# A change to a kernel

A Trainium2 kernel in Tile. Each change is traced through the code before it is run; then its result is given, and at the end why.

## The inputs

From the reference program:

~~~python
D_MODEL = 1024
BATCH = 1
SEQ = 1024
DEPTH = 2
N_HEADS = 8
N_KV_HEADS = 2
HEAD_DIM = 64
ATTN_WIDTH = N_HEADS * HEAD_DIM
KV_WIDTH = N_KV_HEADS * HEAD_DIM
WINDOW = 128
ROT_DIM = HEAD_DIM // 4
ROPE_THETA = 500000.0
HGRN_HEADS = 4
HGRN_HEAD_DIM = 128
HGRN_WIDTH = HGRN_HEADS * HGRN_HEAD_DIM
CHUNK = 64
NORM_EPS = 1e-6
MASK_VALUE = -1e30
SPLITS = (ATTN_WIDTH, KV_WIDTH, KV_WIDTH, ATTN_WIDTH,
          HGRN_WIDTH, HGRN_WIDTH, HGRN_WIDTH, HGRN_WIDTH,
          D_MODEL, D_MODEL)
IN_WIDTH = 2 * ATTN_WIDTH + 2 * KV_WIDTH + 4 * HGRN_WIDTH + 2 * D_MODEL
kernel_name = 'hybrid_swa_sink_hgrn2_gated_merge'
_drawn_inputs = setup_inputs
def setup_inputs(seed: int = 0) -> dict:
    key = jax.random.key(seed)
    ks = jax.random.split(key, 12)
    f32 = jnp.float32
    x = jax.random.normal(ks[0], (BATCH, SEQ, D_MODEL), f32)
    offsets = jax.random.randint(ks[1], (BATCH, 1), 0, 1024, dtype=jnp.int32)
    positions = (jnp.arange(SEQ, dtype=jnp.int32)[None, :] + offsets).astype(jnp.int32)
    norm_w = 1.0 + 0.02 * jax.random.normal(ks[2], (DEPTH, D_MODEL), f32)
    w_in = jax.random.normal(ks[3], (DEPTH, D_MODEL, IN_WIDTH), f32) * D_MODEL ** -0.5
    attn_sinks = 0.5 * jax.random.normal(ks[4], (DEPTH, N_HEADS), f32)
    hgrn_norm_w = 1.0 + 0.02 * jax.random.normal(ks[5], (DEPTH, HGRN_HEAD_DIM), f32)
    w_up_attn = jax.random.normal(ks[6], (DEPTH, ATTN_WIDTH, D_MODEL), f32) * ATTN_WIDTH ** -0.5
    w_up_hgrn = jax.random.normal(ks[7], (DEPTH, HGRN_WIDTH, D_MODEL), f32) * HGRN_WIDTH ** -0.5
    w_out = jax.random.normal(ks[8], (DEPTH, D_MODEL, D_MODEL), f32) * D_MODEL ** -0.5
    lb_logits = 0.1 * jax.random.normal(ks[9], (DEPTH, HGRN_WIDTH), f32)
    final_norm_w = 1.0 + 0.02 * jax.random.normal(ks[10], (D_MODEL,), f32)
    return {'x': x, 'positions': positions, 'norm_w': norm_w, 'w_in': w_in,
            'attn_sinks': attn_sinks, 'hgrn_norm_w': hgrn_norm_w, 'w_up_attn': w_up_attn,
            'w_up_hgrn': w_up_hgrn, 'w_out': w_out, 'lb_logits': lb_logits,
            'final_norm_w': final_norm_w}
def setup_inputs(seed=0):
    import zlib
    import numpy as np
    out = dict(_drawn_inputs(seed))
    spreads = {}
    factors = {'norm_w': 4.126,
     'attn_sinks': 27.08,
     'hgrn_norm_w': 6.191,
     'lb_logits': 8.0,
     'final_norm_w': 8.545}
    for name, (base, spread) in spreads.items():
        noise = np.random.default_rng([zlib.crc32(name.encode()), seed]).standard_normal(out[name].shape)
        drawn = base * np.exp(spread * noise) if base else spread * noise
        out[name] = __import__('jax').numpy.asarray(drawn.astype(out[name].dtype))
    for name, factor in factors.items():
        out[name] = (out[name] * factor).astype(out[name].dtype)
    return out
~~~

## The kernel

This version passes the check below.

~~~python
import math
from contextlib import ExitStack
import numpy as np
import concourse.bass as bass
import concourse.tile as tile
from concourse import mybir
from concourse._compat import with_exitstack
F32 = mybir.dt.float32
F32R = mybir.dt.float32r
I32 = mybir.dt.int32
AF = mybir.ActivationFunctionType
ALU = mybir.AluOpType
AX = mybir.AxisListType
P = 128
T = 1024
D = 1024
DEPTH = 2
NB = T // P
KT = D // P
NH = 8
HD = 64
NHG = 4
EPS = 1e-6
THETA = 500000.0
HALF = 8
IN_W = 5376
OQ, OKV, OZ, OQH, OF, OI, OG, OGA, OGH = 0, 512, 768, 1280, 1792, 2304, 2816, 3328, 4352
NLOW = 5
NSLOT = 38
@with_exitstack
def trunk_kernel(ctx, tc, x, positions, norm_w, w_in, attn_sinks, hgrn_norm_w, w_up_attn,
                 w_up_hgrn, w_out, lb_logits, final_norm_w, c_ident, c_side, c_upper, c_diag, c_lev,
                 c_freq, out):
    nc = tc.nc
    V, S, G, PE = nc.vector, nc.scalar, nc.gpsimd, nc.tensor
    cp = ctx.enter_context(tc.tile_pool(name="cp", bufs=1))
    wp = ctx.enter_context(tc.tile_pool(name="wp", bufs=2))
    sp = ctx.enter_context(tc.tile_pool(name="sp", bufs=NSLOT))
    ap_ = ctx.enter_context(tc.tile_pool(name="ap", bufs=2))
    st = ctx.enter_context(tc.tile_pool(name="st", bufs=3))
    dp = ctx.enter_context(tc.tile_pool(name="dp", bufs=1, space=bass.MemoryType.DRAM))
    pj = ctx.enter_context(tc.tile_pool(name="pj", bufs=3, space=bass.MemoryType.PSUM))
    ps = ctx.enter_context(tc.tile_pool(name="ps", bufs=5, space=bass.MemoryType.PSUM))
    def slot(shape, name, dt=F32):
        return sp.tile(shape, dt, tag="slot", name=name)
    def bank(shape, name):
        return ps.tile(shape, F32, tag="bank", name=name)
    def bcast_row(row, nm):
        t = slot([P, D], nm)
        nc.sync.dma_start(t, row.rearrange("(o d) -> o d", o=1).broadcast_to([P, D]))
        return t
    junk = cp.tile([P, D], F32, name="junk")
    def load_x(b, L):
        xn = slot([P, D], f"x_{L}_{b}")
        nc.sync.dma_start(xn, (x[0] if L == 0 else xd)[b * P:(b + 1) * P])
        return xn
    def load_chunk(w, c0, nm, k=KT, wide=False):
        raw = slot([P, k, P], f"wr_{nm}") if wide else wp.tile([P, k, P], F32, tag="wraw", name=f"wr_{nm}")
        nc.sync.dma_start(raw, w[:, c0:c0 + P].rearrange("(k p) c -> p k c", p=P))
        return raw
    xns = [load_x(b, 0) for b in range(2)]
    wb = bcast_row(norm_w[0], "nw_0")
    ident = cp.tile([P, P], F32, name="ident")
    nc.sync.dma_start(ident, c_ident)
    qkv = [(OQ + j * P, HD ** -0.5) for j in range(4)]
    qkv = [(OKV, 1.0)] + qkv[:2] + [(OKV + P, 1.0)] + qkv[2:]
    raws = [load_chunk(w_in[0], qkv[j][0], f"a0_{j}", wide=j > 1) for j in range(4)]
    xns += [load_x(b, 0) for b in range(2, NB)]
    xd = dp.tile([T, D], F32, name="xd")
    def rsqrt(ssum, n, scale, nm):
        ms = st.tile([P, NB], F32, tag="ms", name=f"ms_{nm}")[:, :n]
        V.tensor_scalar(out=ms, in0=ssum, scalar1=scale, scalar2=EPS, op0=ALU.mult, op1=ALU.add)
        yi = st.tile([P, NB], I32, tag="yi", name=f"yi_{nm}")[:, :n]
        V.tensor_scalar(out=yi, in0=ms.bitcast(I32), scalar1=1, scalar2=None, op0=ALU.logical_shift_right)
        y = st.tile([P, NB], F32, tag="y", name=f"y_{nm}")[:, :n]
        V.tensor_scalar(out=y.bitcast(I32), in0=yi, scalar1=-1.0, scalar2=float(0x5F3759DF),
                        op0=ALU.mult, op1=ALU.add)
        t = st.tile([P, NB], F32, tag="yt", name=f"yt_{nm}")[:, :n]
        for _ in range(3):
            V.tensor_tensor(out=t, in0=y, in1=y, op=ALU.mult)
            V.scalar_tensor_tensor(out=t, in0=t, scalar=-0.5, in1=ms, op0=ALU.mult, op1=ALU.mult)
            V.scalar_tensor_tensor(out=y, in0=t, scalar=1.5, in1=y, op0=ALU.add, op1=ALU.mult)
        return y
    def split_w(raw, nm, shape):
        hi = wp.tile(shape, F32R, tag="whi", name=f"whi_{nm}")
        lo = wp.tile(shape, F32R, tag="wlo", name=f"wlo_{nm}")
        S.copy(hi, raw)
        V.tensor_tensor(out=lo, in0=raw, in1=hi.bitcast(F32), op=ALU.subtract)
        return hi, lo
    def chunk(w, c0, nm, k=KT):
        return split_w(load_chunk(w, c0, nm, k), nm, [P, k, P])
    def proj3(acc, terms):
        n = len(terms)
        for i, (lh, ll, rh, rl) in enumerate(terms):
            PE.matmul(acc, lhsT=ll, rhs=rh, start=i == 0, stop=False)
            PE.matmul(acc, lhsT=lh, rhs=rl, start=False, stop=False)
            PE.matmul(acc, lhsT=lh, rhs=rh, start=False, stop=i == n - 1)
    class HT:
        def __init__(self, nm):
            self.hi = [[slot([P, 2, 512], f"hh_{nm}_{a}_{j}", F32R) for j in range(KT // 2)] for a in range(2)]
            self.lo = [[slot([P, 2, 512], f"hl_{nm}_{a}_{j}", F32R) for j in range(KT // 2)] for a in range(2)]
        def half(self, a, k):
            return self.hi[a][k // 2][:, k % 2], self.lo[a][k // 2][:, k % 2]
        def block(self, b, k):
            a, o = b // 4, (b % 4) * P
            h, l = self.half(a, k)
            return h[:, o:o + P], l[:, o:o + P]
    def norm_scale(xs, wb, nm, pin=False):
        keep = tc.keep_in_program_order if pin else lambda ins: ins
        n = len(xs)
        ss = st.tile([P, NB], F32, tag="ss", name=f"ss_{nm}")[:, :n]
        for j in range(n):
            keep(S.activation(junk, xs[j], AF.Square, accum_out=ss[:, j:j + 1]))
        r = rsqrt(ss, n, 1.0 / D, nm)
        for j in range(n):
            keep(V.scalar_tensor_tensor(out=xs[j], in0=xs[j], scalar=r[:, j:j + 1], in1=wb, op0=ALU.mult,
                                        op1=ALU.mult))
            yield xs[j]
    def norm_blocks(xs, wb, hT, b0, nm):
        norm_turn(norm_scale(xs, wb, nm), hT, b0, nm)
    def norm_turn(ys, hT, b0, nm):
        for b, y in enumerate(ys, b0):
            a, o = b // 4, (b % 4) * P
            for g in range(2):
                tp = bank([P, 4, P], f"tp_{nm}_{b}_{g}")
                for j in range(4):
                    k = 4 * g + j
                    PE.transpose(tp[:, j], y[:, k * P:(k + 1) * P], ident)
                for j in range(2):
                    kp = 2 * g + j
                    hi = hT.hi[a][kp][:, :, o:o + P]
                    S.copy(hi, tp[:, 2 * j:2 * j + 2])
                    V.tensor_tensor(out=hT.lo[a][kp][:, :, o:o + P], in0=tp[:, 2 * j:2 * j + 2],
                                    in1=hi.bitcast(F32), op=ALU.subtract)
    def colsA(wh, wl, hT, nm, use, groups):
        for a, o, n in groups:
            acc = pj.tile([P, n], F32, tag="pj", name=f"pj_{nm}_{a}_{o}")
            terms = []
            for k in range(KT):
                h, l = hT.half(a, k)
                terms.append((wh[:, k], wl[:, k], h[:, o:o + n], l[:, o:o + n]))
            proj3(acc, terms)
            use(a, slice(o, o + n), slice(a * 512 + o, a * 512 + o + n), acc)
    H0, H1 = (0, 0, 512), (1, 0, 512)
    def projA(w, c0, hT, nm, use):
        wh, wl = chunk(w, c0, nm)
        colsA(wh, wl, hT, nm, use, [H0, H1])
    def split_slot(raw, nm, shape):
        hi = slot(shape, f"wh_{nm}", F32R)
        lo = slot(shape, f"wl_{nm}", F32R)
        S.copy(hi, raw)
        V.tensor_tensor(out=lo, in0=raw, in1=hi.bitcast(F32), op=ALU.subtract)
        return hi, lo
    def split_rows(w, c0, n, nm, first=0):
        g = 1024 // n
        res = {}
        for k in range(0, KT, g):
            raw = wp.tile([P, g, n], F32, tag="wraw", name=f"wr_{nm}_{k}")
            nc.sync.dma_start(raw, w[k * P:(k + g) * P, c0:c0 + n].rearrange("(k p) c -> p k c", p=P))
            hi, lo = (split_w if k < first else split_slot)(raw, f"{nm}_{k}", [P, g, n])
            for j in range(g):
                res[k + j] = (hi[:, j], lo[:, j])
        return res
    hT = HT("0")
    for L in range(DEPTH):
        wi = w_in[L]
        tr = []
        def a_chunk(j, w, groups):
            if len(tr) == j:
                tr.append(slot([P, T], f"tr_{L}_{j}"))
            def use(a, o, t, acc):
                S.activation(tr[j][:, t], acc, AF.Copy, scale=qkv[j][1])
            colsA(w[0], w[1], hT, f"a{L}_{j}", use, groups)
        if L == 0:
            hT = HT("0")
            norm_blocks(xns[0:2], wb, hT, 0, "n0_0")
            aw = [split_w(raws[j], f"a0_{j}", [P, KT, P]) for j in range(2)]
            aw += [split_slot(raws[j], f"a0_{j}", [P, KT, P]) for j in range(2, 4)]
            ys = list(norm_scale(xns[2:4], wb, "n0_2", True))
            for j in range(4):
                a_chunk(j, aw[j], [(0, 0, 256)])
            norm_turn(ys, hT, 2, "n0_2")
            ys = list(norm_scale(xns[4:6], wb, "n0_4", True))
            for j in range(4):
                a_chunk(j, aw[j], [(0, 256, 256)])
            norm_turn(ys, hT, 4, "n0_4")
            norm_blocks(xns[6:8], wb, hT, 6, "n0_6")
            for j in range(4):
                a_chunk(j, aw[j], [H1])
            done = 4
            side = cp.tile([P, 2, P], F32, name="side")
            nc.sync.dma_start(side, c_side)
            upper = cp.tile([P, P], I32, name="upper")
            nc.sync.dma_start(upper, c_upper)
            never = cp.tile([P, 1], F32, name="never")
            G.memset(never, -1e30)
            mdiag = cp.tile([P, 32], F32, name="mdiag")
            nc.sync.dma_start(mdiag, c_diag)
            mlev = cp.tile([P, NLOW, 32], I32, name="mlev")
            nc.sync.dma_start(mlev, c_lev)
            freq = cp.tile([P, HALF], F32, name="freq")
            nc.sync.dma_start(freq, c_freq)
            posi = cp.tile([P, NB], I32, name="posi")
            nc.sync.dma_start(posi, positions.rearrange("o (b p) -> p (o b)", p=P))
            sink = cp.tile([P, DEPTH, NH], F32, name="sink")
            nc.sync.dma_start(sink, attn_sinks.rearrange("(o l) h -> o l h", o=1).broadcast_to([P, DEPTH, NH]))
            hnw = cp.tile([P, DEPTH], F32, name="hnw")
            nc.sync.dma_start(hnw, hgrn_norm_w.rearrange("l p -> p l"))
            lbl = cp.tile([P, DEPTH, NHG], F32, name="lbl")
            nc.sync.dma_start(lbl, lb_logits.rearrange("l (h p) -> p l h", p=P))
            lbm = cp.tile([P, NHG], F32, name="lbm")
            tc.keep_in_program_order(V.tensor_tensor(out=lbm, in0=lbl[:, 0], in1=lbl[:, 1], op=ALU.max))
            lbe = cp.tile([P, DEPTH, NHG], F32, name="lbe")
            for l in range(DEPTH):
                V.tensor_tensor(out=lbe[:, l], in0=lbl[:, l], in1=lbm, op=ALU.subtract)
            S.activation(lbe, lbe, AF.Exp)
            lbs = cp.tile([P, NHG], F32, name="lbs")
            V.tensor_tensor(out=lbs, in0=lbe[:, 0], in1=lbe[:, 1], op=ALU.add)
            V.reciprocal(lbs, lbs)
            lsm = cp.tile([P, DEPTH, NHG], F32, name="lsm")
            for l in range(DEPTH):
                V.tensor_tensor(out=lsm[:, l], in0=lbe[:, l], in1=lbs, op=ALU.mult)
            lb = cp.tile([P, DEPTH, NHG], F32, name="lb")
            V.tensor_tensor(out=lb[:, 0], in0=lsm[:, 0], in1=lsm[:, 0], op=ALU.subtract)
            lbc = cp.tile([P, NHG], F32, name="lbc")
            V.tensor_tensor(out=lbc, in0=lsm[:, 0], in1=lsm[:, 1], op=ALU.add)
            V.tensor_tensor(out=lb[:, 1], in0=lbc, in1=lsm[:, 0], op=ALU.subtract)
            oml = cp.tile([P, DEPTH, NHG], F32, name="oml")
            V.tensor_scalar(out=oml, in0=lb, scalar1=-1.0, scalar2=1.0, op0=ALU.mult, op1=ALU.add)
            posf = cp.tile([P, NB], F32, name="posf")
            tc.keep_in_program_order(V.tensor_copy(posf, posi))
            ang = cp.tile([P, NB, HALF], F32, name="ang")
            for b in range(NB):
                V.tensor_scalar(out=ang[:, b], in0=freq, scalar1=posf[:, b:b + 1], scalar2=None, op0=ALU.mult)
            nrn = cp.tile([P, NB, HALF], F32, name="nrn")
            big = 1.5 * 2.0 ** 23
            V.tensor_scalar(out=nrn, in0=ang, scalar1=1.0 / (2.0 * math.pi), scalar2=None, op0=ALU.mult)
            V.tensor_scalar(out=nrn, in0=nrn, scalar1=big, scalar2=None, op0=ALU.add)
            V.tensor_scalar(out=nrn, in0=nrn, scalar1=-big, scalar2=None, op0=ALU.add)
            rest = 2.0 * math.pi
            for bits in (2, 8, 8, 24):
                if bits == 24:
                    c = float(np.float32(rest))
                else:
                    e = math.floor(math.log2(rest))
                    q = 2.0 ** (e - (7 if bits == 8 else 7))
                    c = math.floor(rest / q) * q
                V.scalar_tensor_tensor(out=ang, in0=nrn, scalar=-c, in1=ang, op0=ALU.mult, op1=ALU.add)
                rest -= c
            V.tensor_scalar(out=ang, in0=ang, scalar1=3.1415925, scalar2=-3.1415925, op0=ALU.min, op1=ALU.max)
            cosn = slot([P, NB, P], "cosn")
            G.memset(cosn, 1.0)
            sinn = slot([P, NB, P], "sinn")
            G.memset(sinn, 0.0)
            S.activation(sinn[:, :, HALF:2 * HALF], ang, AF.Sin)
            S.activation(nrn, ang, AF.Sin, scale=0.5)
            V.tensor_scalar(out=sinn[:, :, 0:HALF], in0=sinn[:, :, HALF:2 * HALF], scalar1=-1.0, scalar2=None,
                            op0=ALU.mult)
            V.tensor_copy(sinn[:, :, HD:HD + 2 * HALF], sinn[:, :, 0:2 * HALF])
            V.tensor_tensor(out=nrn, in0=nrn, in1=nrn, op=ALU.mult)
            for j in (0, HALF, HD, HD + HALF):
                V.tensor_scalar(out=cosn[:, :, j:j + HALF], in0=nrn, scalar1=-2.0, scalar2=1.0, op0=ALU.mult,
                                op1=ALU.add)
            cosT = cp.tile([P, T], F32, name="cosT")
            sinT = cp.tile([P, T], F32, name="sinT")
            for src, dst in ((cosn, cosT), (sinn, sinT)):
                for g in range(2):
                    tp = bank([P, 4, P], f"tt_{g}")
                    for j in range(4):
                        PE.transpose(tp[:, j], src[:, 4 * g + j], ident)
                    S.copy(dst[:, g * 512:(g + 1) * 512], tp.rearrange("p j t -> p (j t)"))
            other = [cp.tile([P, T], F32, name=f"other_{j}") for j in range(2)]
            for j in range(2):
                G.memset(other[j], 0.0)
            scT = cp.tile([P, NB, P], F32, name="scT")
            G.memset(scT, 0.0)
        else:
            aw = [chunk(wi, qkv[j][0], f"a{L}_{j}") for j in range(2)]
            for j in range(2):
                a_chunk(j, aw[j], [H0])
            norm_blocks(xnl, wb, hT, 4, f"n{L}_1")
            for j in range(2):
                a_chunk(j, aw[j], [H1])
            done = 2
        LO, HI = slice(0, HD), slice(HD, P)
        qs, ks = [], []
        others, vn = {}, slot([P, NB, P], f"vn_{L}")
        def partner(j):
            if j != 3:
                others[j] = other[(j - j // 3) % 2]
                for r in range(2):
                    for i in range(2):
                        o = r * HD + i * HALF
                        e = r * HD + (1 - i) * HALF
                        nc.sync.dma_start(others[j][o:o + HALF], tr[j][e:e + HALF])
                return
            for g in range(2):
                tp = bank([P, 4, P], f"tv_{L}_{g}")
                for i in range(4):
                    PE.transpose(tp[:, i], tr[3][:, (4 * g + i) * P:(4 * g + i + 1) * P], ident)
                S.copy(vn[:, 4 * g:4 * g + 4], tp)
        def stack(j):
            y, o = slot([P, T], f"y_{L}_{j}"), others[j]
            G.tensor_tensor(out=y, in0=tr[j], in1=cosT, op=ALU.mult)
            V.tensor_tensor(out=o, in0=o, in1=sinT, op=ALU.mult)
            V.tensor_tensor(out=y, in0=y, in1=o, op=ALU.add)
            if j == 0:
                for g, (own, far) in enumerate(((LO, HI), (HI, LO))):
                    ks.append([slot([P, T], f"ks_{L}_{g}_{r}", F32R) for r in range(2)])
                    hi, lo = ks[g][1 - g], ks[g][g]
                    S.copy(hi[own], y[own])
                    V.tensor_tensor(out=lo[own], in0=y[own], in1=hi[own].bitcast(F32), op=ALU.subtract)
                    nc.sync.dma_start(lo[far].bitcast(F32), hi[own].bitcast(F32))
                    nc.sync.dma_start(hi[far].bitcast(F32), lo[own].bitcast(F32))
            else:
                qs.append([slot([P, T], f"qs_{L}_{j}_{r}", F32R) for r in range(2)])
                ql = slot([P, T], f"ql_{L}_{j}", F32R)
                for q, own, far in ((qs[-1][0], LO, HI), (qs[-1][1], HI, LO)):
                    S.copy(q[own], y[own])
                    V.tensor_tensor(out=ql[own], in0=y[own], in1=q[own].bitcast(F32), op=ALU.subtract)
                    nc.sync.dma_start(q[far].bitcast(F32), ql[own].bitcast(F32))
        for j in ([0, 1, 3] if L == 0 else [0, 1]):
            partner(j)
        for j in range(done, 6):
            a_chunk(j, chunk(wi, qkv[j][0], f"a{L}_{j}"), [H0, H1])
            if L == 0 and j == 4:
                stack(0)
                stack(1)
                partner(2)
            elif L == 0:
                stack(2)
            elif j == 2:
                stack(0)
            elif j == 3:
                stack(1)
            elif j == 4:
                stack(2)
            else:
                stack(4)
            partner(j)
        zs = [[slot([P, 2, 512], f"z_{L}_{a}_{j}") for j in range(2)] for a in range(2)]
        zdone, adone = set(), [0, 0]
        probs = {}
        def z(j, w, a):
            def use(a, o, t, acc):
                n = adone[a] * P
                out = zs[a][j // 2][:, j % 2]
                if n:
                    S.activation(acc[:, :n], acc[:, :n], AF.Silu)
                    V.tensor_tensor(out=out[:, :n], in0=acc[:, :n], in1=out[:, :n], op=ALU.mult)
                if n < 512:
                    S.activation(out[:, n:], acc[:, n:], AF.Silu)
                zdone.add((j, a))
            colsA(w[0], w[1], hT, f"z{L}_{j}", use, [(a, 0, 512)])
        def scores(b):
            nm = f"{L}_{b}"
            f = 0 if b else 1
            mx = st.tile([P, NH], F32, tag="mx", name=f"mx_{nm}")
            sm = st.tile([P, NH], F32, tag="sm", name=f"sm_{nm}")
            es = st.tile([P, NH], F32, tag="es", name=f"es_{nm}")
            pr = slot([P, NH, P], f"pr_{nm}")
            qc = slice(b * P, (b + 1) * P)
            kc = slice((b - 1 + f) * P, (b + 1) * P)
            for g in range(2):
                scs = [bank([P, 2, 2, P], f"sc_{nm}_{g}_{r}") for r in range(2)]
                for i in range(2):
                    for r in range(2):
                        PE.matmul(scs[r][:, i, f:].rearrange("p t k -> p (t k)"), lhsT=qs[2 * g + i][r][:, qc],
                                  rhs=ks[g][r][:, kc], start=True, stop=False)
                    for r, own in enumerate((LO, HI)):
                        PE.matmul(scs[r][:, i, f:].rearrange("p t k -> p (t k)"), lhsT=qs[2 * g + i][r][own, qc],
                                  rhs=ks[g][1 - r][own, kc], start=False, stop=True)
                for r in range(2):
                    pv = pr[:, 4 * g:4 * g + 4].rearrange("p (i r) k -> p i r k", r=2)[:, :, r]
                    S.copy(pv, scs[r][:, :, 1])
                    V.copy_predicated(pv, upper.unsqueeze(1).broadcast_to([P, 2, P]),
                                      scs[r][:, :, 0] if b else never.unsqueeze(2).broadcast_to([P, 2, P]))
                V.tensor_reduce(out=mx[:, 4 * g:4 * g + 4], in_=pr[:, 4 * g:4 * g + 4], axis=AX.X, op=ALU.max)
            V.tensor_tensor(out=mx, in0=mx, in1=sink[:, L], op=ALU.max)
            V.tensor_tensor(out=es, in0=sink[:, L], in1=mx, op=ALU.subtract)
            V.tensor_scalar(out=mx, in0=mx, scalar1=-1.0, scalar2=None, op0=ALU.mult)
            S.activation(es, es, AF.Exp)
            for h in range(NH):
                S.activation(pr[:, h], pr[:, h], AF.Exp, bias=mx[:, h:h + 1], accum_out=sm[:, h:h + 1])
            V.tensor_tensor(out=sm, in0=sm, in1=es, op=ALU.add)
            V.reciprocal(sm, sm)
            V.tensor_tensor(out=pr, in0=pr, in1=sm.unsqueeze(2).broadcast_to([P, NH, P]), op=ALU.mult)
            probs[b] = pr
        def values(b):
            nm = f"{L}_{b}"
            pr = probs.pop(b)
            av = bank([P, 4, P], f"av_{nm}")
            for g in range(2):
                tp = bank([P, 2, 2, P], f"tp_{nm}_{g}")
                for j in range(4):
                    PE.transpose(tp[:, j % 2, j // 2], pr[:, 4 * g + j], ident)
                pT = slot([P, 2, 4, P], f"pT_{nm}_{g}")
                for pt in ([0, 1] if b else [1]):
                    V.tensor_tensor(out=pT[:, pt], in0=tp.rearrange("p r i q -> p (r i) q"),
                                    in1=side[:, pt].unsqueeze(1).broadcast_to([P, 4, P]), op=ALU.mult)
                for pt in ([0, 1] if b else [1]):
                    for r in range(2):
                        PE.matmul(av[r * HD:(r + 1) * HD, 2 * g:2 * g + 2].rearrange("p h q -> p (h q)"),
                                  lhsT=vn[:, b if pt else b - 1, g * HD:(g + 1) * HD],
                                  rhs=pT[:, pt, 2 * r:2 * r + 2].rearrange("p h q -> p (h q)"),
                                  start=pt == 0 or b == 0, stop=pt == 1)
            a, o = b // 4, (b % 4) * P
            for j in range(2):
                z = zs[a][j][:, :, o:o + P]
                n = [(2 * j + i, a) in zdone for i in range(2)]
                if n[0] == n[1]:
                    n = [n[0]]
                for i, have in enumerate(n):
                    c = slice(i, i + 1 if len(n) > 1 else 2)
                    if have:
                        V.tensor_tensor(out=z[:, c], in0=av[:, 2 * j:2 * j + 2][:, c], in1=z[:, c], op=ALU.mult)
                    else:
                        S.copy(z[:, c], av[:, 2 * j:2 * j + 2][:, c])
            adone[a] += 1
        for u in range(NB):
            if u % 2 == 0:
                zw = chunk(wi, OZ + u // 2 * P, f"z{L}_{u // 2}")
            z(u // 2, zw, u % 2)
            if u == 0:
                if L == 0:
                    stack(4)
                stack(5)
            if u > 2:
                values(u - 3)
            if u:
                scores(u - 1)
        def split_act(src, nm):
            res = []
            for a in range(2):
                row = []
                for j in range(2):
                    hi = slot([P, 2, 512], f"{nm}h_{a}_{j}", F32R)
                    lo = slot([P, 2, 512], f"{nm}l_{a}_{j}", F32R)
                    S.copy(hi, src[a][j])
                    V.tensor_tensor(out=lo, in0=src[a][j], in1=hi.bitcast(F32), op=ALU.subtract)
                    row.append((hi, lo))
                res.append(row)
            return res
        bt = [[None] * 2 for _ in range(2)]
        for h in range(NHG):
            nm = f"{L}_{h}"
            if h == NHG - 1:
                asp = split_act(zs, f"a{L}")
            f1 = slot([P, T], f"f1_{nm}")
            R = slot([P, T], f"R_{nm}")
            Q = slot([P, T], f"Q_{nm}")
            gs = slot([P, T], f"gs_{nm}")
            def use_f(a, o, t, acc):
                S.activation(f1[:, t], acc, AF.Sigmoid)
                S.activation(R[:, t], acc, AF.Sigmoid, scale=-1.0)
            def use_q(a, o, t, acc):
                S.activation(Q[:, t], acc, AF.Silu)
            def use_g(a, o, t, acc):
                S.activation(gs[:, t], acc, AF.Silu)
            projA(wi, OF + h * P, hT, f"f{nm}", use_f)
            if h:
                finish_head()
            if h == 0:
                values(NB - 3)
                scores(NB - 1)
            projA(wi, OQH + h * P, hT, f"qh{nm}", use_q)
            if h == 0:
                values(NB - 2)
                values(NB - 1)
                wis = split_rows(wi, OI, 512, f"i{L}")
                it = [slot([P, NB, P], f"i_{L}_{j}") for j in range(NHG)]
                for b in range(NB):
                    acc = pj.tile([P, 512], F32, tag="pj", name=f"pi_{L}_{b}")
                    proj3(acc, [hT.block(b, k) + wis[k] for k in range(KT)])
                    for j in range(NHG):
                        if j % 2:
                            S.copy(it[j][:, b], acc[:, j * P:(j + 1) * P])
                        else:
                            V.tensor_copy(it[j][:, b], acc[:, j * P:(j + 1) * P])
            V.tensor_scalar(out=f1, in0=f1, scalar1=oml[:, L, h:h + 1], scalar2=lb[:, L, h:h + 1],
                            op0=ALU.mult, op1=ALU.add)
            V.tensor_scalar(out=R, in0=R, scalar1=oml[:, L, h:h + 1], scalar2=None, op0=ALU.mult)
            def low(lv):
                for c in range(NB):
                    for q in range(4):
                        o = c * P + q * 32
                        PE.matmul(lv[q * 32:(q + 1) * 32, c], lhsT=R[:, o:o + 32], rhs=Q[:, o:o + 32],
                                  start=True, stop=True)
            tab = slot([P, T], f"tab_{nm}")
            F = f1
            off = 0
            def grow(hh):
                nonlocal F, off
                n = T // (2 * hh)
                Fv = F[:, 0:2 * n].rearrange("p (n j) -> p n j", j=2)
                Qv = Q.rearrange("p (n j e) -> p n j e", j=2, e=hh)
                Rv = R.rearrange("p (n j e) -> p n j e", j=2, e=hh)
                V.tensor_tensor(out=Qv[:, :, 1], in0=Qv[:, :, 1], in1=Fv[:, :, 0:1].broadcast_to([P, n, hh]),
                                op=ALU.mult)
                V.tensor_tensor(out=Rv[:, :, 0], in0=Rv[:, :, 0], in1=Fv[:, :, 1:2].broadcast_to([P, n, hh]),
                                op=ALU.mult)
                Fn = tab[:, off:off + n]
                V.tensor_tensor(out=Fn, in0=Fv[:, :, 0], in1=Fv[:, :, 1], op=ALU.mult)
                off += n
                F = Fn
            acc = ap_.tile([P, NB, 32], F32, tag="acc", name=f"acc_{nm}", bufs=1)
            lvs = bank([P, 2, NB, 32], f"lv_{nm}_0")
            low(lvs[:, 0])
            V.tensor_tensor(out=Q, in0=Q, in1=f1, op=ALU.mult)
            V.tensor_tensor(out=acc, in0=lvs[:, 0], in1=mdiag.unsqueeze(1).broadcast_to([P, NB, 32]), op=ALU.mult)
            for lv in range(NLOW):
                j = (lv + 1) % 2
                if j == 0:
                    lvs = bank([P, 2, NB, 32], f"lv_{nm}_{lv + 1}")
                low(lvs[:, j])
                V.copy_predicated(acc, mlev[:, lv].unsqueeze(1).broadcast_to([P, NB, 32]), lvs[:, j])
                grow(1 << lv)
            for q in range(4):
                G.tensor_copy(scT[q * 32:(q + 1) * 32, :, q * 32:(q + 1) * 32], acc[q * 32:(q + 1) * 32])
            l32 = bank([P, NB, 32], f"l32_{nm}")
            for c in range(NB):
                for q in (0, 2):
                    o = c * P + q * 32
                    PE.matmul(l32[q * 32:(q + 1) * 32, c], lhsT=R[:, o:o + 32], rhs=Q[:, o + 32:o + 64],
                              start=True, stop=True)
            for q in (0, 2):
                S.copy(scT[q * 32:(q + 1) * 32, :, (q + 1) * 32:(q + 2) * 32], l32[q * 32:(q + 1) * 32])
            grow(32)
            l64 = bank([P, NB, 64], f"l64_{nm}")
            for c in range(NB):
                o = c * P
                PE.matmul(l64[0:64, c], lhsT=R[:, o:o + 64], rhs=Q[:, o + 64:o + 128], start=True, stop=True)
            S.copy(scT[0:64, :, 64:128], l64[0:64])
            grow(64)
            kn = slot([P, NB, P], f"kn_{nm}")
            for g in range(2):
                tp = bank([P, 4, P], f"tn_{nm}_{g}")
                for j in range(4):
                    PE.transpose(tp[:, j], R[:, (4 * g + j) * P:(4 * g + j + 1) * P], ident)
                S.copy(kn[:, 4 * g:4 * g + 4], tp)
            SS = slot([P, NB, P], f"S_{nm}")
            for g in range(2):
                kv = bank([P, 4, P], f"kv_{nm}_{g}")
                n = 4 if g == 0 else 3
                for j in range(n):
                    c = 4 * g + j
                    PE.matmul(kv[:, j], lhsT=kn[:, c], rhs=it[h][:, c], start=True, stop=True)
                for j in range(n):
                    c = 4 * g + j
                    if c == 0:
                        V.tensor_copy(SS[:, 1], kv[:, 0])
                    else:
                        V.scalar_tensor_tensor(out=SS[:, c + 1], in0=SS[:, c], scalar=F[:, c:c + 1],
                                               in1=kv[:, j], op0=ALU.mult, op1=ALU.add)
            ot = slot([P, NB, P], f"o_{nm}")
            so = st.tile([P, NB], F32, tag="so", name=f"so_{nm}")
            pos_ = []
            for g in range(2):
                po = bank([P, 4, P], f"po_{nm}_{g}")
                for j in range(4):
                    c = 4 * g + j
                    PE.matmul(po[:, j], lhsT=scT[:, c], rhs=it[h][:, c], start=True, stop=c == 0)
                    if c:
                        PE.matmul(po[:, j], lhsT=Q[:, c * P:(c + 1) * P], rhs=SS[:, c], start=False, stop=True)
                S.copy(ot[:, 4 * g:4 * g + 4], po)
                sq = tab[:, 0:512].rearrange("p (j v) -> p j v", j=4)
                S.activation(sq, ot[:, 4 * g:4 * g + 4], AF.Square)
                V.tensor_reduce(out=so[:, 4 * g:4 * g + 4], in_=sq, axis=AX.X, op=ALU.add)
            ro = rsqrt(so, NB, 1.0 / P, f"o{nm}")
            V.tensor_tensor(out=ot, in0=ot, in1=ro.unsqueeze(2).broadcast_to([P, NB, P]), op=ALU.mult)
            projA(wi, OG + h * P, hT, f"g{nm}", use_g)
            def finish_head(h=h, nm=nm, ot=ot, gs=gs):
                for a in range(2):
                    if h % 2 == 0:
                        bt[a][h // 2] = slot([P, 2, 512], f"b_{L}_{a}_{h // 2}")
                    tp = bank([P, 4, P], f"tb_{nm}_{a}")
                    for j in range(4):
                        PE.transpose(tp[:, j], ot[:, 4 * a + j], ident)
                    V.scalar_tensor_tensor(out=bt[a][h // 2][:, h % 2], in0=tp.rearrange("p j q -> p (j q)"),
                                           scalar=hnw[:, L:L + 1], in1=gs[:, a * 512:(a + 1) * 512],
                                           op0=ALU.mult, op1=ALU.mult)
        def up_chunk(w, m, nm):
            raw = wp.tile([P, 4, 2 * P], F32, tag="wraw", name=f"wr_{nm}")
            nc.sync.dma_start(raw, w[:, m * P:(m + 2) * P].rearrange("(k p) c -> p k c", p=P))
            return split_w(raw, nm, [P, 4, 2 * P])
        def up(a, j, w, src, dst, nm):
            acc = pj.tile([P, 512], F32, tag="pj", name=f"pu_{nm}")
            c = slice(j * P, (j + 1) * P)
            proj3(acc, [(w[0][:, k, c], w[1][:, k, c], src[a][k // 2][0][:, k % 2], src[a][k // 2][1][:, k % 2])
                        for k in range(4)])
            S.copy(dst, acc)
        u1 = [slot([P, T], f"u1_{L}_{m}") for m in range(KT)]
        for m in range(0, KT, 2):
            w = up_chunk(w_up_attn[L], m, f"ua{L}_{m}")
            for j in range(2):
                for a in range(2):
                    up(a, j, w, asp, u1[m + j][:, a * 512:(a + 1) * 512], f"ua{L}_{m + j}_{a}")
            if m == 0:
                finish_head()
        bsp = split_act(bt, f"b{L}")
        u2 = [[slot([P, 2, 512], f"u2_{L}_{a}_{j}") for j in range(4)] for a in range(2)]
        for a in range(2):
            for m in range(0, KT, 2):
                w = up_chunk(w_up_hgrn[L], m, f"uh{L}_{a}_{m}")
                for j in range(2):
                    up(a, j, w, bsp, u2[a][m // 2][:, j], f"uh{L}_{a}_{m + j}")
        mg = [[None] * KT for _ in range(2)]
        for m in range(KT):
            def use_a(a, o, t, acc, m=m):
                S.activation(acc, acc, AF.Sigmoid)
                V.tensor_tensor(out=u1[m][:, t], in0=acc, in1=u1[m][:, t], op=ALU.mult)
            def use_h(a, o, t, acc, m=m):
                u = u2[a][m // 2][:, m % 2]
                S.activation(acc, acc, AF.Sigmoid)
                V.tensor_tensor(out=u, in0=acc, in1=u, op=ALU.mult)
                V.tensor_tensor(out=u, in0=u, in1=u1[m][:, t], op=ALU.add)
                g = slot([P, 2, 512], f"mg_{L}_{m}_{a}", F32R)
                S.copy(g[:, 0], u)
                V.tensor_tensor(out=g[:, 1], in0=u, in1=g[:, 0].bitcast(F32), op=ALU.subtract)
                mg[a][m] = g
            projA(wi, OGA + m * P, hT, f"ga{L}_{m}", use_a)
            projA(wi, OGH + m * P, hT, f"gh{L}_{m}", use_h)
        last = L == DEPTH - 1
        def load_wo(n, nm):
            return split_rows(w_out[L], n * 512, 512, f"o{L}_{n}_{nm}", 0 if n else 4)
        if last:
            wo = [load_wo(0, "l")]
            xns = [load_x(b, L) for b in range(4)]
            wo.append(load_wo(1, "l"))
            wb = bcast_row(final_norm_w, "fnw")
            def part(b, n, acc, ks):
                a, o = b // 4, (b % 4) * P
                for k in ks:
                    lh, ll = mg[a][k][:, 0, o:o + P], mg[a][k][:, 1, o:o + P]
                    PE.matmul(acc, lhsT=ll, rhs=wo[n][k][0], start=k == 0, stop=False)
                    PE.matmul(acc, lhsT=lh, rhs=wo[n][k][1], start=False, stop=False)
                    PE.matmul(acc, lhsT=lh, rhs=wo[n][k][0], start=False, stop=k == KT - 1)
            sums = {}
            def add(b, n, acc):
                xn = xns[b][:, n * 512:(n + 1) * 512]
                V.tensor_tensor(out=xn, in0=acc, in1=xn, op=ALU.add)
                if n == 0:
                    sums[b] = st.tile([P, 2], F32, tag="fs", name=f"fs_{b}", bufs=5)
                S.activation(junk[:, n * 512:(n + 1) * 512], xn, AF.Square, accum_out=sums[b][:, n:n + 1])
            def finish(b):
                V.tensor_tensor(out=sums[b][:, 0:1], in0=sums[b][:, 0:1], in1=sums[b][:, 1:2], op=ALU.add)
                r = rsqrt(sums[b][:, 0:1], 1, 1.0 / D, f"fin_{b}")
                for n in range(2):
                    c = slice(n * 512, (n + 1) * 512)
                    V.scalar_tensor_tensor(out=xns[b][:, c], in0=xns[b][:, c], scalar=r, in1=wb[:, c],
                                           op0=ALU.mult, op1=ALU.mult)
                    nc.sync.dma_start(out[0, b * P:(b + 1) * P, c], xns[b][:, c])
            accs = [pj.tile([P, 512], F32, tag="pj", name=f"po_{L}_{j}_0") for j in range(3)]
            accs.append(bank([P, 512], f"po_{L}_3_0"))
            for k in range(0, KT, 2):
                for b in range(4):
                    part(b, 0, accs[b], (k, k + 1))
            for b in range(4):
                add(b, 0, accs[b])
            for b in range(NB):
                if b > 3:
                    xns.append(load_x(b, L))
                for n in ([1] if b < 4 else [0, 1]):
                    acc = pj.tile([P, 512], F32, tag="pj", name=f"po_{L}_{b}_{n}")
                    part(b, n, acc, range(KT))
                    add(b, n, acc)
                finish(b)
        else:
            wb = bcast_row(norm_w[L + 1], f"nw_{L + 1}")
            hT = HT(f"{L + 1}")
            for a in range(2):
                xns = [load_x(4 * a + j, L) for j in range(4)]
                for n in range(2):
                    accs = [pj.tile([P, 512], F32, tag="pj", name=f"po_{L}_{a}_{n}_{j}") for j in range(3)]
                    accs.append(bank([P, 512], f"po_{L}_{a}_{n}_3"))
                    for k in range(0, KT, 2):
                        nm = f"o{L}_{a}_{n}_{k}"
                        raw = wp.tile([P, 2, 512], F32, tag="wraw", name=f"wr_{nm}")
                        nc.sync.dma_start(raw, w_out[L][k * P:(k + 2) * P, n * 512:(n + 1) * 512]
                                          .rearrange("(k p) c -> p k c", p=P))
                        wh, wl = split_w(raw, nm, [P, 2, 512])
                        for j in range(4):
                            for i in range(2):
                                lh = mg[a][k + i][:, 0, j * P:(j + 1) * P]
                                ll = mg[a][k + i][:, 1, j * P:(j + 1) * P]
                                PE.matmul(accs[j], lhsT=ll, rhs=wh[:, i], start=k + i == 0, stop=False)
                                PE.matmul(accs[j], lhsT=lh, rhs=wl[:, i], start=False, stop=False)
                                PE.matmul(accs[j], lhsT=lh, rhs=wh[:, i], start=False, stop=k + i == KT - 1)
                    for j in range(4):
                        xn = xns[j][:, n * 512:(n + 1) * 512]
                        V.tensor_tensor(out=xn, in0=accs[j], in1=xn, op=ALU.add)
                    if (a, n) == (1, 0):
                        norm_blocks(xnl, wb, hT, 0, f"n{L + 1}_0")
                for j in range(4):
                    b = 4 * a + j
                    nc.sync.dma_start(xd[b * P:(b + 1) * P], xns[j])
                xnl = xns
def _constants():
    p = np.arange(P)
    past = p[:, None] > p[None, :]
    side = np.stack([past, ~past], axis=1).astype(np.float32)
    upper = (p[None, :] > p[:, None]).astype(np.int32)
    s, t = (p % 32)[:, None], np.arange(32)[None, :]
    diag = (s == t).astype(np.float32)
    lev = np.stack([(s // (2 * h) == t // (2 * h)) & (s % (2 * h) < h) & (t % (2 * h) >= h)
                    for h in (1, 2, 4, 8, 16)], axis=1).astype(np.int32)
    freq = np.power(np.float32(THETA), -np.arange(HALF, dtype=np.float32) * np.float32(2.0 / 16)).astype(np.float32)
    return {"c_ident": np.eye(P, dtype=np.float32), "c_side": side, "c_upper": upper, "c_diag": diag, "c_lev": lev,
            "c_freq": np.ascontiguousarray(np.broadcast_to(freq, (P, HALF)))}
_INS = ["x", "positions", "norm_w", "w_in", "attn_sinks", "hgrn_norm_w", "w_up_attn", "w_up_hgrn",
        "w_out", "lb_logits", "final_norm_w"]
_OUTS = [((1, T, D), "float32")]
def kernel(**inputs):
    import concourse.bacc as _bacc
    from concourse.bass_utils import run_bass_kernel_spmd as _run
    nc = _bacc.Bacc("TRN2", target_bir_lowering=False, num_devices=1)
    given = {n: inputs[n] for n in _INS}
    given.update(_constants())
    arrays, args = {}, []
    for name, a in given.items():
        a = np.ascontiguousarray(a)
        arrays[f"in_{name}_dram"] = a
        args.append(nc.dram_tensor(f"in_{name}_dram", a.shape, mybir.dt.from_np(a.dtype), kind="ExternalInput").ap())
    for i, (shape, dtype) in enumerate(_OUTS):
        dt = mybir.dt.from_np(np.dtype(dtype))
        args.append(nc.dram_tensor(f"out_{i}_dram", shape, dt, kind="ExternalOutput").ap())
    with tile.TileContext(nc) as tc:
        trunk_kernel(tc, *args)
    r = _run(nc, [arrays], core_ids=[0])
    return r.results[0]["out_0_dram"]
~~~

## The check

Each version is built for the chip and then run in the instruction-level simulator with its race detector on. The run must end, and the outputs must be finite and agree with the reference within bounds. A version can fail by a data race, a semaphore race, a deadlock, NaN or inf, wrong values, a read of memory that it has not written, or a refusal by the build. The simulator fills memory that was never written with NaN and refuses most reads of bytes that still belong to an earlier tile. Tile gives a tile its slot at its first write; tiles of one tag take their slots in the order in which the code first writes them, while other ready work may be reordered; a deadlock over slots is found when the kernel is built.

## Change 1, to the kernel above

~~~diff
--- before.py
+++ after.py
@@ -356,8 +356,6 @@
             nm = f"{L}_{b}"
             f = 0 if b else 1
             mx = st.tile([P, NH], F32, tag="mx", name=f"mx_{nm}")
-            sm = st.tile([P, NH], F32, tag="sm", name=f"sm_{nm}")
-            es = st.tile([P, NH], F32, tag="es", name=f"es_{nm}")
             pr = slot([P, NH, P], f"pr_{nm}")
             qc = slice(b * P, (b + 1) * P)
             kc = slice((b - 1 + f) * P, (b + 1) * P)
@@ -377,6 +375,12 @@
                                       scs[r][:, :, 0] if b else never.unsqueeze(2).broadcast_to([P, 2, P]))
                 V.tensor_reduce(out=mx[:, 4 * g:4 * g + 4], in_=pr[:, 4 * g:4 * g + 4], axis=AX.X, op=ALU.max)
             V.tensor_tensor(out=mx, in0=mx, in1=sink[:, L], op=ALU.max)
+            probs[b] = (pr, mx)
+        def softmax(b):
+            nm = f"{L}_{b}"
+            pr, mx = probs[b]
+            sm = st.tile([P, NH], F32, tag="sm", name=f"sm_{nm}")
+            es = st.tile([P, NH], F32, tag="es", name=f"es_{nm}")
             V.tensor_tensor(out=es, in0=sink[:, L], in1=mx, op=ALU.subtract)
             V.tensor_scalar(out=mx, in0=mx, scalar1=-1.0, scalar2=None, op0=ALU.mult)
             S.activation(es, es, AF.Exp)
@@ -385,10 +389,9 @@
             V.tensor_tensor(out=sm, in0=sm, in1=es, op=ALU.add)
             V.reciprocal(sm, sm)
             V.tensor_tensor(out=pr, in0=pr, in1=sm.unsqueeze(2).broadcast_to([P, NH, P]), op=ALU.mult)
-            probs[b] = pr
         def values(b):
             nm = f"{L}_{b}"
-            pr = probs.pop(b)
+            pr, _ = probs.pop(b)
             av = bank([P, 4, P], f"av_{nm}")
             for g in range(2):
                 tp = bank([P, 2, 2, P], f"tp_{nm}_{g}")
@@ -417,6 +420,13 @@
                     else:
                         S.copy(z[:, c], av[:, 2 * j:2 * j + 2][:, c])
             adone[a] += 1
+        def attend(u):
+            if u > 3:
+                values(u - 4)
+            if 0 < u <= NB:
+                scores(u - 1)
+            if 1 < u <= NB + 1:
+                softmax(u - 2)
         for u in range(NB):
             if u % 2 == 0:
                 zw = chunk(wi, OZ + u // 2 * P, f"z{L}_{u // 2}")
@@ -425,10 +435,8 @@
                 if L == 0:
                     stack(4)
                 stack(5)
-            if u > 2:
-                values(u - 3)
-            if u:
-                scores(u - 1)
+            attend(u)
+        attend(NB)
         def split_act(src, nm):
             res = []
             for a in range(2):
@@ -457,16 +465,15 @@
                 S.activation(Q[:, t], acc, AF.Silu)
             def use_g(a, o, t, acc):
                 S.activation(gs[:, t], acc, AF.Silu)
-            projA(wi, OF + h * P, hT, f"f{nm}", use_f)
-            if h:
-                finish_head()
+            for u, (c, n, use) in enumerate(((OF, "f", use_f), (OQH, "qh", use_q))):
+                w = chunk(wi, c + h * P, f"{n}{nm}")
+                for a, half in enumerate((H0, H1)):
+                    colsA(w[0], w[1], hT, f"{n}{nm}", use, [half])
+                    if h == 0 and 2 * u + a < 3:
+                        attend(NB + 1 + 2 * u + a)
+                if h and u == 0:
+                    finish_head()
             if h == 0:
-                values(NB - 3)
-                scores(NB - 1)
-            projA(wi, OQH + h * P, hT, f"qh{nm}", use_q)
-            if h == 0:
-                values(NB - 2)
-                values(NB - 1)
                 wis = split_rows(wi, OI, 512, f"i{L}")
                 it = [slot([P, NB, P], f"i_{L}_{j}") for j in range(NHG)]
                 for b in range(NB):
~~~

### Trace

1. The diff, hunk by hunk.
 - `scores(b)` no longer makes `sm` and `es`, which are st-pool tags with 3 bufs each.
 - The tail of `scores` becomes `softmax(b)`. `probs[b] = (pr, mx)` is set before it, and `sm`/`es` are made inside it.
 - `values` unpacks `pr, _ = probs.pop(b)`.
 - New `attend(u)` runs `values(u - 4)`, `scores(u - 1)` and `softmax(u - 2)`, each under its own bound.
 - The z loop calls `attend(u)`, then `attend(NB)` follows.
 - In head 0 the f and qh projections run half by half, with `attend(NB + 1 + 2 * u + a)` between halves. The old direct calls of `values` and `scores` go.
 - Tags touched: "slot" (38), "bank" (5), "pj" (3), "mx"/"sm"/"es" (3 each), and wraw/whi/wlo (2 each).

2. Is every block covered once, in the right order?
 - In the z loop: u=0 does nothing; u=1 does scores(0); u=2 does scores(1), softmax(0); u=3 does scores(2), softmax(1); u=4 does values(0), scores(3), softmax(2); u=7 does values(3), scores(6), softmax(5).
 - `attend(8)`: values(4), scores(7) (`0 < u <= NB` holds), softmax(6).
 - Head 0: the inner index 2u+a takes 0, 1, 2, 3 and the test `< 3` admits the first three, so the calls are attend(9), attend(10) and attend(11).
 - attend(9) gives values(5) and softmax(7), since `u <= NB + 1` holds at 9. attend(10) gives values(6) and attend(11) gives values(7).
 - All eight blocks pass through scores at b+1, softmax at b+2 and values at b+4. No `probs.pop` precedes its softmax, so no block's probabilities are used unnormalised.

3. Do the names moved into `softmax` exist? It reads `pr`, `mx`, `sink[:, L]`, `nm`, `sm` and `es`. `nm` is set on its first line, `pr, mx = probs[b]` supplies two, and `sm`/`es` are made there. `f`, `qc` and `kc` are used only in the part left in `scores`. `sm[:, h:h + 1]` gets all 8 columns from `accum_out` before the add, and `es` is written by the subtract before the Exp. Nothing is read unwritten.

4. Does `mx` outlive its ring? mx(b) is written in scores(b). Then scores(b+1) writes mx(b+1), and only afterwards does softmax(b) read mx(b) for the last time, as the bias of the Exps. Two are live at most, against bufs=3. `sm` and `es` live inside one softmax. No slot wait can close a cycle here.

5. The slot pool is the tight place, because each `pr` is now held one trip longer. Counting live 4 KiB tiles in the z phase from u=4 on:
 - hT: 2 halves × 4 × (hi, lo) = 16.
 - ks: 2 groups × 2 = 4. qs: j = 1, 2, 4, 5, times 2 = 8.
 - vn 1, zs 4 (the fourth from u=5 on). Sum 33.
 - In values(u-4) the live `pr` tiles are u-4, u-3, u-2, which makes 3, plus one `pT` in code order (the first group's is finished before the second is written). Total 37.
 - In scores(u-1), after values(u-4) has released its own: pr u-3, u-2, u-1, total 36.
 The peak of 37 lies under `NSLOT = 38`.

6. Are f1 and R added on top of that? They are first written by the f half H0, after attend(8). scores(7) in attend(8) is the last reader of qs and ks, so 12 slots have a release that needs nothing later. At attend(9): 16 + vn 1 + zs 4 + pr 5, 6, 7 + pT 1 + f1, R 2 = 27. The old order wrote f1 and R while scores(7) was still to come: 33 + 2 + pr 5, 6 + pT 1 = 38. The new order is looser at that point. After attend(11), `split_rows` takes 8 and `it` takes 4: 16 + 4 + f1, R, Q 3 + 12 = 35.

7. What of the early end, u=0? `stack(4)` and `stack(5)` run before any `pr` exists, since at u=0 they stand before the attend call, and attend(0) is empty. That stretch gains no slot.

8. The bookkeeping between z and values is sensitive to the delay, so it is run by hand.
 - u=4: z(2,0) sees `adone[0] = 0`, so n=0 and the whole Silu goes to zs[0][1][:, 0]. values(0) follows. For j=0 both entries are in zdone and it multiplies. For j=1, (2,0) is done and (3,0) is not, so `n` has two entries: `c = slice(0, 1)` multiplies and `slice(1, 2)` copies av raw.
 - u=5: z(2,1) with adone[1]=0, then values(1) likewise.
 - u=6: z(3,0) has n = 256. It multiplies columns 0..255, which values(0) and values(1) copied, and writes the Silu to 256..511. values(2) then finds both present and multiplies.
 - u=7: z(3,1) with adone[1]=0 writes a full half. values(3) multiplies. values(4..7) on half 1 all multiply.
 Each element gets exactly one Silu factor, and none is read before its write. On the operands, `V.tensor_tensor` takes av from PSUM and z from SBUF, one PSUM input, as the Trainium skill's PSUM page requires.

9. PSUM rings: in code order `scores` holds two banks per group, released by the copies and predicated copies before the next group. `values` holds av plus one tp. No bank is carried from one attend stage to another, since softmax works on SBUF only. At most 2 of 5 are needed. An accumulator of `colsA` is emptied by `use` before attend runs, so pj is untouched.

10. Is the start flag in `values` disturbed by the interleaving? av is its own bank tile, and `start=pt == 0 or b == 0` with both column groups closing on `pt == 1` is unedited. No foreign matmul targets that bank while it is live, so the zero-region clearing of the PSUM page cannot reach it from the interleaved projections.

11. The weight ring and Python scope in the new loop: `chunk` runs once per projection, f then qh, the old order, and only one pair is held. zw's last read is z at u=7. The loop rebinds `u, c, n, use, w, a, half`; the functions called take `a`, `u` or `n` as parameters or locals. `attend(u)` has its own `u`. `finish_head()` runs at `h and u == 0` after both f halves, as before, with defaults bound from the previous head. `asp = split_act(zs, ...)` comes at head 3, long after values(7).

12. Weighing: no fault was found. The riskiest new access is the third live `pr` in the 38-slot ring, closed by 33 + 3 + 1 = 37 together with `attend(NB)`, which finishes scores(7) before f1 and R are written. Next is the partial multiply at u=6, closed by `n = adone[a] * P`. The arithmetic per block is unaltered. The forecast is that the version builds, ends and agrees with the reference.

Verdict before the run: it passes the check (chance of passing: 94 in 100).

### Result

The version passed the check.

## Why change 1 passed

A near version deadlocked:

~~~text
DeadlockException: Deadlock detected!
Tile wr_i0_4_1999 (needed by I-2000, InstDMACopy from kernel.py::159) is waiting for a slot of tag 'wraw' of pool 'wp' (bufs=2); all of that tag's slots are held by wr_i0_0_1987, wr_i0_2_1993.
[cut]
~~~

From that version to this one:

~~~diff
--- before.py
+++ after.py
@@ -437,4 +437,5 @@
                 stack(5)
             attend(u)
+        attend(NB)
         def split_act(src, nm):
             res = []
@@ -469,6 +470,6 @@
                 for a, half in enumerate((H0, H1)):
                     colsA(w[0], w[1], hT, f"{n}{nm}", use, [half])
-                    if h == 0:
-                        attend(NB + 2 * u + a)
+                    if h == 0 and 2 * u + a < 3:
+                        attend(NB + 1 + 2 * u + a)
                 if h and u == 0:
                     finish_head()
~~~

The tight resource is tag "slot", 38 tiles. To make room for the delayed `softmax`, `values` runs one trip later, at `u - 4` in place of `u - 3`, so three `pr` tiles are live when it starts.

Through `attend(NB)` the count is hT 16, ks 4, qs 8, vn 1, zs 4 = 33, plus three `pr` and one `pT`: 37. Because `attend(NB)` stands before head 0, `scores(7)` has made the last read of ks and qs before `use_f` first writes `f1` and `R`. At `attend(9)` the need is 27.

The near version has no such line and calls `attend(NB + 2 * u + a)` after each half. `f1` and `R` are therefore written before `attend(8)`: 33 + 2 + `pr` 4, 5, 6 = 38. The first `pT` of `values(4)` would be the 39th. The 12 ks and qs slots are freed only after the matmuls of `scores(7)`, whose `scs` tiles come behind the `av` of `values(4)` in the order of tag "bank", and that `av` is first written by a matmul that reads that `pT`.

The printed part of the message names only 'wraw', held by wr_i0_0_1987 and wr_i0_2_1993. With `first=0`, `split_rows` sends those to `split_slot`, whose outputs queue for the same "slot" tag. The 'wraw' wait is thus likely the downstream symptom. The printed part does not show the slot tag's holders. First-write order within a tag, the rule that decides, is stated with the check.

On a chip. No chip run of this version is shown, and a pass in the simulator leaves that open.

The trace in hindsight. The forecast was right. Step 6 decided it, with step 5's base count: step 6 places `attend(NB)` before `f1` and `R`, and the counts of 37 in step 5 and 27 in step 6 recount correctly, as do the old order's 38 and the later 35. The trace did not compute the alternative of 39, but it named the line that prevents it. The pass settles the doubts about the slot ring and the partial Silu multiply of step 8. No step rested on left-out lines.

To carry over. When a software-pipeline stage is delayed so that one more tile per trip stays live, count the shared tag at each first write across the loop's end, and check that the last reader of the large held operands comes before the next phase's first tiles. A deadlock message may name a different tag that is only waiting behind the full one.
